# A change to a kernel

A Trainium2 kernel in Tile. Each change is traced through the code before it is run; then its result is given, and at the end why.

## The inputs

From the reference program:

~~~python
D_MODEL = 1024
BATCH = 1
SEQ = 2048
DEPTH = 1
DEC_BATCH = 1
DEC_SEQ = 32
PAST_LEN = 2048
CHUNK = 64
W_A = D_MODEL // 4
W_B = D_MODEL // 4
W_C = D_MODEL // 4
W_D = D_MODEL // 4
MIX_WIDTH = W_A + W_B + W_C + W_D
POOL_WINDOWS = (2, 4, 8, 16)
N_POOL = 4
POOL_GW = W_A // N_POOL
POOL_HIST = 15
H_B = 4
DH_B = W_B // H_B
BAND_CHUNKS = 8
ATTN_WINDOW = BAND_CHUNKS * CHUNK
REL_CLIP = 256
H_C = 4
DK_C = W_C // H_C
DV_C = W_C // H_C
CONV_W = 4
QKV_C = 3 * W_C
H_D = 4
DK_D = W_D // (2 * H_D)
DV_D = W_D // H_D
WK_D = H_D * DK_D
GLA_RANK = 16
GLA_GATE_NORM = 16.0
D_FF = 4 * D_MODEL
EPS = 1e-6
NEG_INF = -1e30
PROJ_SIZES = (W_A, 3 * W_B, QKV_C, W_C, H_C, H_C, WK_D, WK_D, W_D, W_D, GLA_RANK)
IN_COLS = W_A + 3 * W_B + QKV_C + W_C + 2 * H_C + 2 * WK_D + 2 * W_D + GLA_RANK
kernel_name = 'hybrid_streaming_encoder_step'
_drawn_inputs = setup_inputs
def setup_inputs(seed: int = 0) -> dict:
    key = jax.random.key(seed)
    ks = jax.random.split(key, 32)
    f32 = jnp.float32
    def nrm(i, shape, scale):
        return scale * jax.random.normal(ks[i], shape, f32)
    l_b = min(ATTN_WINDOW, PAST_LEN)
    dt = jnp.exp(jax.random.uniform(ks[20], (DEPTH, H_C), f32, math.log(1e-3), math.log(1e-1)))
    return {
        'x_prompt': nrm(0, (BATCH, SEQ, D_MODEL), 1.0),
        'x_sample': nrm(1, (DEC_BATCH, DEC_SEQ, D_MODEL), 1.0),
        'cache_pool': nrm(2, (DEPTH, DEC_BATCH, POOL_HIST, W_A), 1.0),
        'cache_attn_k': nrm(3, (DEPTH, DEC_BATCH, H_B, l_b, DH_B), 1.0),
        'cache_attn_v': nrm(4, (DEPTH, DEC_BATCH, H_B, l_b, DH_B), 1.0),
        'state_conv': nrm(5, (DEPTH, DEC_BATCH, CONV_W - 1, QKV_C), 1.0),
        'state_delta': nrm(6, (DEPTH, DEC_BATCH, H_C, DK_C, DV_C), DK_C ** -0.5),
        'state_gla': nrm(7, (DEPTH, DEC_BATCH, H_D, DK_D, DV_D), 1.0),
        'attn_norm_g': 1.0 + nrm(8, (DEPTH, D_MODEL), 0.05),
        'w_in': nrm(9, (DEPTH, D_MODEL, IN_COLS), D_MODEL ** -0.5),
        'pool_w': nrm(10, (DEPTH, N_POOL, POOL_GW, POOL_GW), POOL_GW ** -0.5),
        'pool_scale': 1.0 + nrm(11, (DEPTH, W_A), 0.1),
        'rel_bias': nrm(12, (DEPTH, H_B, 2 * REL_CLIP + 1), 0.5),
        'conv_w': nrm(13, (DEPTH, CONV_W, QKV_C), CONV_W ** -0.5),
        'a_log': jnp.log(jax.random.uniform(ks[14], (DEPTH, H_C), f32, 1.0, 16.0)),
        'dt_bias': dt + jnp.log(-jnp.expm1(-dt)),
        'delta_norm_g': 1.0 + nrm(15, (DEPTH, DV_C), 0.05),
        'gla_w_gk': nrm(16, (DEPTH, GLA_RANK, WK_D), GLA_RANK ** -0.5),
        'gla_b_gk': nrm(17, (DEPTH, WK_D), 0.1),
        'gla_norm_g': 1.0 + nrm(18, (DEPTH, DV_D), 0.05),
        'w_out': nrm(19, (DEPTH, MIX_WIDTH, D_MODEL), MIX_WIDTH ** -0.5),
        'mlp_norm_g': 1.0 + nrm(21, (DEPTH, D_MODEL), 0.05),
        'w_up': nrm(22, (DEPTH, D_MODEL, D_FF), D_MODEL ** -0.5),
        'w_down': nrm(23, (DEPTH, D_FF, D_MODEL), 0.5 * D_FF ** -0.5),
        'final_norm_g': 1.0 + nrm(24, (D_MODEL,), 0.05),
    }
def setup_inputs(seed=0):
    import zlib
    import numpy as np
    out = dict(_drawn_inputs(seed))
    spreads = {}
    factors = {'rel_bias': 3.312,
     'delta_norm_g': 4.427,
     'gla_norm_g': 4.211,
     'pool_scale': 2.687,
     'mlp_norm_g': 3.393}
    for name, (base, spread) in spreads.items():
        noise = np.random.default_rng([zlib.crc32(name.encode()), seed]).standard_normal(out[name].shape)
        drawn = base * np.exp(spread * noise) if base else spread * noise
        out[name] = jnp.asarray(drawn.astype(out[name].dtype))
    for name, factor in factors.items():
        out[name] = (out[name] * factor).astype(out[name].dtype)
    return out
~~~

## The kernel

This version passes the check below. Parts that the changes do not touch are left out, as marked.

~~~python
import math
from contextlib import ExitStack
import numpy as np
import concourse.bass as bass
import concourse.tile as tile
from concourse import mybir
F32 = mybir.dt.float32
F32R = mybir.dt.float32r
BF16 = mybir.dt.bfloat16
U8 = mybir.dt.uint8
AF = mybir.ActivationFunctionType
ALU = mybir.AluOpType
AX = mybir.AxisListType
PSUM = bass.MemoryType.PSUM
DRAM = bass.MemoryType.DRAM
P = 128
D = 1024
SEQ = 2048
NS = 32
NBLK = 4
# ... lines 21 to 31 left out
def _consts():
# ... lines 33 to 50 left out
    put("inv16", 1.0 / np.minimum(win[:, :, None], np.arange(1, 17)[None, None, :]))
    put("chunk", (p[:, None] // 64) == np.arange(2)[None, :])
    put("hm", (p[:, None] // 32) == np.arange(4)[None, :])
    put("par", ((p[:, None] // 32) % 2) == np.arange(2)[None, :])
# ... lines 55 to 60 stand in the diff
        kw = {} if bufs is None else {"bufs": bufs}
        self.t = pool.tile(shape, F32, name=f"{tag}_{k.uid()}", tag=tag, **kw)
        self.done = set()
        self.last = None
    def mm(self, out, r0, m, lhsT, rhs, bank=0):
        qs = {(bank, q) for q in range(r0 // 32, (r0 + m + 31) // 32)}
        have = qs & self.done
        assert not have or have == qs
        self.done |= qs
        return self.order(self.k.nc.tensor.matmul(out, lhsT, rhs, start=not have, stop=True, skip_group_check=True))
    def tr(self, out, src, n):
        return self.order(self.k.nc.tensor.transpose(out, src, self.k.c["ident"][:n, :n]))
    def order(self, ins):
        if self.last is not None:
            self.k.tc.add_manual_dep(
                ins.ins, self.last.ins.name,
                mybir.DependencyInfo(mybir.DependencyClass.NoSync, mybir.DependencyReason.DATA),
                reason="order in a bank")
        self.last = ins
        return ins
def bc(ap, shape):
    return ap.broadcast_to(shape)
class K:
    def __init__(self, tc, a):
        self.tc, self.nc, self.a = tc, tc.nc, a
        self.n = 0
# ... lines 87 to 93 stand in the diff
        return self.n
    def spawn(self, gen, must=True):
        w = next(gen, None)
        if w is not None:
            self.jobs.append([gen, w, must])
    def tick(self):
        for j in list(self.jobs):
            j[1] -= 1
            if j[1] <= 0:
                w = next(j[0], None)
                if w is None:
                    self.jobs.remove(j)
                else:
                    j[1] = w
    def drain(self, all=False):
        while any(j[2] or all for j in self.jobs):
            self.tick()
    def store(self, dst, src, wait=2, key=None):
        self.todo[key] = self.todo.get(key, 0) + 1
        def later():
            yield wait
            self.nc.scalar.dma_start(dst, src)
            self.todo[key] -= 1
        self.spawn(later())
    def ready(self, *keys):
        return all(k in self.done and not self.todo.get(k) for k in keys)
    def setup(self, ctx):
        nc, tc, a = self.nc, self.tc, self.a
        nc.scalar.preload_act_table_set("natural_log_exp_and_others")
        cp = ctx.enter_context(tc.tile_pool(name="cst", bufs=1))
        self.cp = cp
        self.dp = ctx.enter_context(tc.tile_pool(name="dram", bufs=1, space=DRAM))
        self.x2d = self.dp.tile([SEQ + NS, D], F32, name="x2d", tag="x2d")
# ... lines 127 to 139 left out
        self.ld = pool("ld", 4)
# ... lines 141 to 174 left out
    def bias(self):
# ... lines 176 to 190 left out
        for h in range(4):
            src = flat[h, 127:127 + 767 * P].rearrange("(p n) -> p n", n=767)[:, 0:640]
            nc.sync.dma_start(nb[:, h], src)
        nc.gpsimd.memset(nb[0:64, :, 576:640], BIG)
        nc.gpsimd.memset(nb[64:128, :, 0:64], BIG)
        self.done.add("st")
    def rstd(self, x, n):
        nc = self.nc
        j = self.sgt(528).bitcast(BF16)[:, 0:D]
        s = self.nk.tile([P, 1], F32, name="ss", tag="ss", bufs=4)
# ... lines 201 to 204 left out
    def split(self, hi, lo, src, scale=None, eng=None):
        nc = self.nc
        if scale is None:
            nc.scalar.copy(hi, src)
            (eng or nc.vector).tensor_tensor(lo, src, hi.bitcast(F32), ALU.subtract)
        else:
            nc.scalar.activation(hi, src, AF.Copy, scale=scale)
            nc.vector.scalar_tensor_tensor(lo, src, scale, hi.bitcast(F32), ALU.mult, ALU.subtract)
    def wtile(self):
        return self.wt.tile([P, 4 * 280], F32R, name="wt", tag="wt")
    def wdma(self, src, ncols):
        out = []
        for q in range(2):
            raw = self.ld.tile([P, 4 * 280], F32, name="ldt", tag="ld")[:, 0:4 * ncols]
# ... lines 219 to 244 stand in the diff
        w = sum(ns)
        for k2 in range(4):
            ps = PT(self, pool, [P, 512], tag)
# ... lines 248 to 253 left out
            for kk in range(2):
                k = 2 * k2 + kk
                self.split(dst[:, k, 0, o:o + w], dst[:, k, 1, o:o + w], ps.t[:, kk * w:kk * w + w], g[:, k:k + 1])
            yield 0.5 * len(ns)
    def xrows(self, b, u):
        if u == 0:
            xs = [self.ld.tile([P, 4 * 280], F32, name="xt", tag="ld")[:, 0:D] for _ in range(2)]
# ... lines 261 to 263 left out
        for z, x in enumerate(xs):
            self.nc.sync.dma_start(x, self.a["x_prompt_t"][2 * b + u][:, 4 * z:4 * z + 4, :])
        return xs
    def xnorm(self, b, xs, n):
        nc = self.nc
        add = nc.vector
        acc = None
        for x in xs:
            for z in range(0, 4, 2):
                sq = self.sgt()[:, 0:2 * n].rearrange("p (k n) -> p k n", k=2)
                nc.scalar.activation(sq, x[:, z:z + 2], AF.Square)
                if acc is None:
                    acc = sq
                else:
                    add.tensor_tensor(acc, acc, sq, ALU.add)
        f = acc[:, 0]
        add.tensor_tensor(f, f, acc[:, 1], ALU.add)
        yield 4
        ps = self.aux()
        ps.mm(ps.t[:, 0:n], 0, P, self.c["ones"], f)
        nc.scalar.activation(f, ps.t[:, 0:n], AF.Ln, bias=self.eps, scale=1.0 / D)
        nc.scalar.activation(f, f, AF.Exp, scale=-0.5)
        for x in xs:
            if b:
                nc.gpsimd.tensor_tensor(x, x, bc(f.unsqueeze(1), [P, 4, n]), ALU.mult)
            else:
                for z in range(4):
                    nc.vector.tensor_tensor(x[:, z], x[:, z], f, ALU.mult)
    def xsplit(self, xs, o, n):
        hT = self.hT.rearrange("p (k z n) -> p k z n", k=8, z=2)
        for k in range(8):
            self.split(hT[:, k, 0, o:o + n], hT[:, k, 1, o:o + n], xs[k // 4][:, k % 4], self.ag[:, k:k + 1])
    def gemm_fm(self, w, ct, hT, b, odd, halves):
        cs = slice(128 * ct, 128 * ct + 128)
        if b:
            ps = PT(self, self.pg, [P, 512], "g")
            for ts in (slice(0, 256), slice(256, 512)) if halves else (slice(0, 512),):
                for k in range(8):
                    hi, lo = w[k]
# ... lines 303 to 312 stand in the diff
            pt = [(S, S.t[:, 0:256], 0), (S, S.t[:, 512:800], 1)]
        else:
            pt = [(q, q.t[:, 0:w], 0) for w, q in ((256, PT(self, self.pg, [P, 512], "g")), (288, PT(self, self.pg, [P, 512], "g")))]
        for z, (q, t, bank) in enumerate(pt):
            ts = slice(256 * z, 256 + 288 * z)
            for k in range(8):
                hi, lo = w[k]
# ... lines 320 to 327 stand in the diff
        ps = PT(self, self.pg, [P, 512], "g")
        for k in range(8):
            hi, lo = w[k]
# ... lines 331 to 336 stand in the diff
            return self.wk.tile([P, 48], F32, name="sgs", tag="sgs", bufs=8)[:, 0:min(w, 48)]
        return self.wk.tile([P, 528], F32, name="sg", tag="sg", bufs=self.nsg)[:, 0:w]
    def aux(self):
        return PT(self, self.pa, [P, 512], "a")
    def spill_fm(self, seg, b, idx, src, n, key):
# ... lines 342 to 344 left out
        self.store(dst, src.rearrange("p (t w) -> p t w", w=w), key=(key, seg, b))
    def spill_tm(self, seg, t, idx, src, m, key):
        self.store(self.tmd[seg][t, 0:m, idx, :], src, key=(key, seg, t // 4))
    def conv(self, pieces, n, ct, tail, newtail):
        nc = self.nc
        w = self.cw
        acc = self.sgt(n=n)[:, :n]
        hist = tail[:, ct]
        for z, (ps, o, m) in enumerate(pieces):
            nc.vector.tensor_scalar_mul(acc[:, o:o + m], ps[:, :m], w[:, ct, 3:4])
            for j in (2, 1, 0):
                s = 3 - j
                nc.vector.scalar_tensor_tensor(acc[:, o + s:o + m], ps[:, 0:m - s], w[:, ct, j:j + 1], acc[:, o + s:o + m], ALU.mult, ALU.add)
                nc.vector.scalar_tensor_tensor(acc[:, o:o + s], hist[:, 3 - s:3], w[:, ct, j:j + 1], acc[:, o:o + s], ALU.mult, ALU.add)
            hist = newtail[:, ct] if z + 1 == len(pieces) else self.wk.tile([P, 3], F32, name="pt3", tag="pt3", bufs=2)
            nc.vector.tensor_copy(hist, ps[:, m - 3:m])
        e = self.sgt(n=n)[:, :n]
        nc.scalar.activation(e, acc, AF.Exp, scale=-1.0)
        nc.scalar.activation(e, e, AF.Ln, bias=self.one)
        nc.scalar.activation(e, e, AF.Exp, scale=-1.0)
        nc.gpsimd.tensor_tensor(acc, acc, e, ALU.mult)
        return acc
    def l2(self, seg, b, x, ct, n):
        nc = self.nc
        sq = self.sgt(n=n)[:, :n]
        nc.scalar.activation(sq, x, AF.Square)
        yield 4
        ps = self.aux()
        ps.mm(ps.t[:, :n], 0, P, self.c["bones"], sq)
        nc.scalar.activation(sq, ps.t[:, :n], AF.Ln, bias=self.eps)
        nc.scalar.activation(sq, sq, AF.Exp, scale=-0.5)
        nc.vector.scalar_tensor_tensor(x, x, 0.125 if ct < 2 else 1.0, sq, ALU.mult, ALU.mult)
        self.spill_fm(seg, b, 6 + ct, x, n, "c")
    def silu_tm(self, ps, g, m):
        nc = self.nc
        t = self.sgt()
        x, e = t[:m, 0:256], t[:m, 256:512]
        nc.scalar.activation(e, ps, AF.Exp, scale=-1.0)
        nc.vector.tensor_tensor(x.rearrange("p (h d) -> p h d", d=64), ps.rearrange("p (h d) -> p h d", d=64),
                                bc(g[:m].unsqueeze(1), [m, 4, 64]), ALU.mult)
# ... lines 385 to 388 left out
    def stage_in(self, b):
        nc, a = self.nc, self.a
# ... lines 391 to 397 stand in the diff
            raws = self.wdma(src[0], 256)
            self.xnext2 = self.xrows(0, 1)
            xs = self.tl.tile([P, D], F32, name="x0", tag="lc", bufs=1)[:, 0:8 * NS].rearrange("p (k n) -> p k n", k=8)
            xs = [xs[:, 0:4], xs[:, 4:8]]
            for z in range(2):
                nc.sync.dma_start(xs[z], a["x_sample_t"][:, 4 * z:4 * z + 4])
# ... lines 404 to 410 stand in the diff
                next(g)
        ws = {0: self.wnext}
        for seg, n in segs:
            abl[seg] = self.res.tile([P, max(1, n // 128), 24], F32, name="abl", tag=f"abl{seg}")
            tail[seg] = self.res.tile([P, 6, 3], F32, name="tail", tag=f"tail{seg}", bufs=2)
        ptail[0] = self.z3 if b == 0 else self.tail
        if b == 0:
            hist, hc = self.sgt(), (self.sgt(), self.sgt())
            nc.sync.dma_start(hist[0:15, 0:256], a["cache_pool"])
            for z in range(2):
                nc.sync.dma_start(hc[z][0:3, 0:384], a["state_conv"][:, 384 * z:384 * z + 384])
            ptail[1] = self.res.tile([P, 6, 3], F32, name="stail", tag="tail1", bufs=2)
            uh = self.res.tile([P, 2, 16], F32, name="uhs", tag="uh", bufs=2)
            def history():
                yield 1
                ps = self.aux()
                for q in range(2):
                    ps.tr(ps.t[:, 16 * q:16 * q + 15], hist[0:15, 128 * q:128 * q + 128], 15)
# ... lines 429 to 434 left out
        def sink_c(piece):
            def f(seg, n, ct, pieces):
                c6 = 2 * (piece - 3) + ct
                x = self.conv(pieces, n, c6, ptail[seg], tail[seg])
# ... lines 439 to 448 left out
        def sink_u(seg, n, ct, pieces):
            for ps, o, m in pieces:
                nc.scalar.copy(ua[seg][:, ct, 16 + o:16 + o + m], ps[:, :m])
        def sink_fm(idx, scales, key):
            def f(seg, n, ct, pieces):
                x = self.sgt(n=n)[:, :n]
                for ps, o, m in pieces:
                    if scales[ct] is None:
                        nc.vector.tensor_copy(x[:, o:o + m], ps[:, :m])
                    else:
                        nc.scalar.mul(x[:, o:o + m], ps[:, :m], scales[ct])
                self.spill_fm(seg, b, idx + ct, x, n, key)
            return f
        def sink_tm(idx, eng, key):
            def f(seg, i, t, m, ps):
                x = self.sgt()[:m, 0:256]
                (nc.scalar.copy if eng else nc.vector.tensor_copy)(x, ps[:m, 0:256])
                self.spill_tm(seg, t, idx, x, m, key)
            return f
        sinks = {("fm", 3): sink_c(3), ("fm", 4): sink_c(4), ("fm", 5): sink_c(5), ("zab", 0): sink_z,
                 ("tm", 0): sink_tm(0, 1, "a"), ("fm", 1): sink_fm(2, (-0.125, -0.125), "a"), ("fm", 2): sink_fm(4, (None, None), "a"),
                 ("tm", 1): sink_tm(2, 0, "g"), ("tm", 2): sink_g, ("fm", 6): sink_fm(12, (32 ** -0.5, None), "g"), ("fm", 0): sink_u}
        nfm = 0
        last = len(order) - 1
        ends = {m: max(order.index(k) for k in ks) for m, ks in (("z", [("zab", 0)]), ("a", [("tm", 0), ("fm", 1), ("fm", 2)]),
                                                                ("g", [("tm", 1), ("tm", 2), ("fm", 6)]))}
# ... lines 475 to 481 stand in the diff
                    norms = [self.xnorm(b + 1, self.xnext, 256)]
                    self.spawn(norms[0])
                elif z == last:
# ... lines 485 to 491 stand in the diff
                    ua[seg] = self.res.tile([P, 2, 16 + n], F32, name="ua", tag=f"ua{seg}")
                    if seg == 1:
# ... lines 494 to 498 left out
            if key[0] == "fm":
                gs = []
                for ct in range(2):
                    nfm += 1
                    gs.append(self.gemm_fm(w, ct, hT, b, nfm % 2 and ("a", 0, 0) not in self.done, z == 0))
                if z == 0:
                    for g in gs:
                        if b == 0 and g is gs[1]:
                            for n in norms:
# ... lines 508 to 525 stand in the diff
                                    pass
                                self.xsplit((self.xnext, self.xnext2)[i - 2], (0, 256)[i - 2], 256)
            for mark, e in ends.items():
                if z == e:
                    for seg, n in segs:
                        self.done.add((mark, seg, b))
            if key[0] == "zab":
                self.tail = tail[0]
                for seg, n in segs:
                    self.decay(seg, b, abl[seg], n)
                    self.spawn(self.gla_pre(seg, b, abl[seg], n))
                def pre_jobs():
                    while any(self.todo.get(("c", seg, b)) for seg, _ in segs):
                        yield 1
                    yield from self.delta_pre(b)
                self.spawn(pre_jobs())
            if key == ("fm", 0):
                for seg, n in segs:
                    if seg == 0 and b + 1 < NBLK:
                        self.uh = self.res.tile([P, 2, 16], F32, name="uh", tag="uh", bufs=2)
                        nc.vector.tensor_copy(self.uh, ua[0][:, :, n:n + 16])
                    self.spawn(self.pool_mix(seg, b, ua[seg], n, seg == 0 and b == 0), False)
        for seg, n in segs:
            if seg == 1:
                self.spawn(self.rows_out(ua[1], tail[1], n, a["o_pool_s"], a["o_conv_s"]), False)
            elif b == NBLK - 1:
                self.spawn(self.rows_out(ua[0], tail[0], n, a["o_pool_p"], a["o_conv_p"]), False)
    def pool_mix(self, seg, b, ua, n, first):
# ... lines 554 to 556 left out
        for q in range(2):
            u = ua[:, q]
            s2 = self.sgt(w=528, n=n)
            s4 = self.sgt(w=528, n=n)
            g.tensor_tensor(s2[:, 1:L], u[:, 1:L], u[:, 0:L - 1], ALU.add)
            if q == 0:
                g.tensor_tensor(s4[64:, 3:L], s2[64:, 3:L], s2[64:, 1:L - 2], ALU.add)
                g.tensor_copy(s4[:64, 16:L], s2[:64, 16:L])
            else:
                g.tensor_tensor(s4[:, 3:L], s2[:, 3:L], s2[:, 1:L - 2], ALU.add)
                g.tensor_tensor(s2[:, 7:L], s4[:, 7:L], s4[:, 3:L - 4], ALU.add)
                g.tensor_tensor(s4[64:, 16:L], s2[64:, 16:L], s2[64:, 8:L - 8], ALU.add)
# ... lines 569 to 609 left out
        S.done = set()
# ... lines 611 to 624 left out
        return self.wk.tile([P, 256], F32, name="sqo", tag="sqo", bufs=3)
# ... lines 626 to 685 left out
        ps = self.aux()
# ... lines 687 to 692 left out
    def decay(self, seg, b, z, n):
# ... lines 694 to 697 left out
        g, be, e = t[:m, :, 0:4], t[:m, :, 4:8], t[:m, :, 8:12]
# ... lines 699 to 710 left out
    def delta_pre(self, b):
        nc = self.nc
        v, wk, C = nc.vector, self.dk, self.c
# ... lines 714 to 718 left out
        def load(seg, T, t, m, cs, nch):
            c = self.tl.tile([P, 6, P], F32, name="lc", tag="lc", bufs=1, padded_shape=[P, 8, P])
            nc.sync.dma_start(c[:, :, :m], self.fmd[seg][T, :, 6:12, 0:m])
            return c
        def sums(seg, T, t, m, cs, nch):
            g = self.gb[seg][b][0][:, t]
            gt = wk.tile([P, 4, P], F32, name="gt", tag="gt")
            nc.gpsimd.tensor_tensor(gt[:m, :, :m], bc(g.unsqueeze(2), [m, 4, m]), bc(C["triu"][:m, :m].unsqueeze(1), [m, 4, m]), ALU.mult)
            return gt
        nxt = sums(*ent[0])
        c = load(*ent[0])
        yield 1
        for z, (seg, T, t, m, cs, nch) in enumerate(ent):
            chs = [slice(64 * q, 64 * q + cs) for q in range(nch)]
            g, be, egl = (x[:, t] for x in self.gb[seg][b])
# ... lines 734 to 741 left out
            dec = wk.tile([P, 4, 64], F32, name="dec", tag="dec")
            for q, ch in enumerate(chs):
                v.tensor_tensor(dec[ch, :, :cs], pbv[ch, :, 64 * q:64 * q + cs], bc(G[ch].unsqueeze(2), [cs, 4, cs]), ALU.subtract)
            eg = wk.tile([P, 2, P], F32, name="eg", tag="eg")
            for rr in range(2):
                nc.scalar.activation(eg[64 * rr:64 * rr + 64, :, :m], pbv[64 * rr:64 * rr + 64, rr::2, :m], AF.Exp)
            v.scalar_tensor_tensor(dec[:m, :, :cs], dec[:m, :, :cs], 0.0, bc(C["maskT"][:m, :cs].unsqueeze(1), [m, 4, cs]), ALU.min, ALU.add)
            nc.scalar.activation(dec[:m, :, :cs], dec[:m, :, :cs], AF.Exp)
            nc.gpsimd.tensor_copy(egl.rearrange("p (c h) -> p h c", c=2)[:, :, 0:nch], eg[:, :, cs - 1:m:cs])
            db = wk.tile([P, 4, 64], F32, name="db", tag="db")
            nc.gpsimd.tensor_tensor(db[:m, :, :cs], dec[:m, :, :cs], bc(be.unsqueeze(2), [m, 4, cs]), ALU.mult)
            qke = wk.tile([P, 4, P], F32, name="qke", tag="qke")
            nc.gpsimd.tensor_tensor(qke[:, 0:2, :m], c[:, 0:2, :m], eg[:, :, :m], ALU.mult)
            nc.gpsimd.tensor_tensor(qke[:, 2:4, :m], c[:, 2:4, :m], eg[:, :, :m], ALU.mult)
            self.store(self.fmd[seg][T, :, 15:19, 0:m], qke[:, :, :m], key=("d", seg, b))
            if z + 1 < len(ent):
                nxt = sums(*ent[z + 1])
            yield 1
            kvq = wk.tile([P, 3, 4, 64], F32, name="kvq", tag="kvq", padded_shape=[P, 4, 4, 64])
            at = wk.tile([P, 4, 64], F32, name="at", **({"tag": "at", "bufs": 4} if seg == 0 else {"tag": "U"}))
            if cs < 64:
                v.memset(kvq[:m, 2], 0.0)
            for rr in range(2):
# ... lines 765 to 773 left out
                v.tensor_tensor(kvq[:m, 2, rr::2, :cs], pv[:m, 0, :, :cs], dec[:m, rr::2, :cs], ALU.mult)
                v.tensor_tensor(at[:m, rr::2, :cs], pv[:m, 1, :, :cs], db[:m, rr::2, :cs], ALU.mult)
                if rr == 0:
                    v.tensor_tensor(kvq[:m, 0], h4(pq.t[:m, 256:512]), bc(dec[:m, :, cs - 1:cs], [m, 4, 64]), ALU.mult)
                else:
                    nc.scalar.copy(kvq[:m, 1], h4(pq.t[:m, 256:512]))
            self.store(self.tmd[seg][T, 0:m, 4:7, :], kvq[:m].rearrange("p x h j -> p x (h j)"), key=("d", seg, b))
# ... lines 781 to 784 left out
            ats.append(at)
            if z + 1 < len(ent):
                c = load(*ent[z + 1])
# ... lines 788 to 817 left out
        for z, (seg, T, t, m, cs, nch) in enumerate(ent):
            U = wk.tile([P, 4, 64], F32, name="U", tag="U")
# ... lines 820 to 840 left out
        for seg in {e[0] for e in ent}:
            self.done.add(("d", seg, b))
    def load_delta(self, seg, t, n):
# ... lines 844 to 846 left out
        tk = self.tl.tile([P, 5, 4, 64], F32, name="ltk", tag="ltk")
# ... lines 848 to 850 left out
    def delta(self, seg, tiles, nch, cs):
        nxt = self.load_delta(seg, tiles[0], nch * cs)
        yield
        for t in tiles:
            cur = nxt
            if t != tiles[-1]:
                nxt = self.load_delta(seg, t + 1, nch * cs)
            yield from self.delta_tile(seg, t, nch, cs, *cur)
    def delta_tile(self, seg, t, nch, cs, qke, tk):
# ... lines 860 to 862 left out
        v, wk = nc.vector, self.dc
        qe, ke = qke[:, 0:2], qke[:, 2:4]
        kd, vt, qk, U = (tk[:, z] for z in range(4))
        be, egl = (x[:, t % 4] for x in self.gb[seg][t // 4][1:3])
# ... lines 867 to 942 left out
        wk = self.gk
# ... lines 944 to 988 left out
    def gla(self, seg, tiles, nch, cs):
        nc = self.nc
        st = self.sg[seg]
        v, wk, C = nc.vector, self.gk, self.c
# ... lines 993 to 1055 left out
        for seg in range(2):
# ... lines 1057 to 1077 left out
        ps = self.aux()
# ... lines 1079 to 1093 left out
        ps = self.aux()
# ... lines 1095 to 1106 left out
    def out_proj(self, groups):
        nc, a = self.nc, self.a
        free = [self.hT[:, 2048 * z:2048 * z + 2048].rearrange("p (k z n) -> p k z n", k=8, z=2) for z in range(4)]
        queue = [t for g in groups for t in g]
        place = {}
        def load():
# ... lines 1113 to 1115 left out
            m, seg, q, _, _ = self.out_tile(t)
# ... lines 1117 to 1119 left out
            y = self.ld.tile([P, 4 * 280], F32, name="yt", tag="ld")
            yv = y[:, 0:8 * m].rearrange("p (k w) -> p k w", k=8)
            nc.sync.dma_start(yv, self.mixd[seg][q, :, :, 0:m])
            h = free.pop(0) if t < 16 else self.hT[:, 8192:].rearrange("p (k z n) -> p k z n", k=8, z=2)
            self.split(h[:, :, 0, 0:m], h[:, :, 1, 0:m], yv)
            place[t] = h
        def xload(q, t):
            m, seg, _, src, _ = self.out_tile(t)
            xr = self.xr.tile([P, 256], F32, name="xr", tag="xr")
            nc.sync.dma_start(xr[:m], src[:, 256 * q:256 * q + 256])
            return xr
        parts = [(g, q) for z, g in enumerate(groups) for q in (range(4), range(3, -1, -1))[z % 2]]
        units = [(z, t) for z, (g, q) in enumerate(parts) for t in g]
        new = lambda z: not z or parts[z][1] != parts[z - 1][1]
        wn = self.wload(a["w_o"][0], 256)
        for _ in groups[0]:
            load()
        nxt = xload(parts[0][1], units[0][1])
        for n, (z, t) in enumerate(units):
            g, q = parts[z]
            while t not in place:
                load()
                if t not in place:
                    yield 1.3
            if t == g[0] and new(z):
                w = wn
                ahead = next((y for y in range(z + 1, len(parts)) if new(y)), None)
                self.last_part = ahead is None
                wn = None if ahead is None else self.wload(a["w_o"][parts[ahead][1]], 256)
            xr = nxt
            if n + 1 < len(units):
# ... lines 1151 to 1171 stand in the diff
                if not work:
                    continue
                live = True
# ... lines 1175 to 1178 left out
                st[1] += (2.6 if w is None else w) * rate
                while st[1] >= 1.0 and work:
                    st[1] -= 1.0
                    if next(g, g) is g:
                        work.pop(0)
                        if not work or not work[0][0]():
                            break
# ... lines 1186 to 1189 left out
    def phase1(self):
        nc, tc, a = self.nc, self.tc, self.a
        self.right = ExitStack()
        pool = lambda n, b: self.right.enter_context(tc.tile_pool(name=n, bufs=b, side="right"))
        big, self.xr = pool("big", 1), pool("xr", 2)
        hT = big.tile([P, 8 * 2 * 544], F32R, name="hT", tag="hT")
        self.hT = hT
        with ExitStack() as ctx:
            pool = lambda n, b, **kw: ctx.enter_context(tc.tile_pool(name=n, bufs=b, **kw))
# ... lines 1199 to 1210 left out
            self.fmd = [self.dp.tile([nt, P, 19, w], F32, name=f"fmd{q}", tag=f"fmd{q}") for q, (nt, w) in enumerate(((16, P), (1, NS)))]
            self.tmd = [self.dp.tile([nt, w, 8, 256], F32, name=f"tmd{q}", tag=f"tmd{q}") for q, (nt, w) in enumerate(((16, P), (1, NS)))]
            self.mixd = [self.dp.tile([nt, P, 8, w], F32, name=f"mixd{q}", tag=f"mixd{q}") for q, (nt, w) in enumerate(((16, P), (1, NS)))]
# ... lines 1214 to 1217 left out
            def fill():
                for b in range(NBLK):
                    for z, w in enumerate(self.stage_in(b)):
# ... lines 1221 to 1225 left out
                yield from self.out_proj([[0, 1, 2, 3, 16], range(4, 8), range(8, 12), range(12, 15), [15]])
            def sample_delta():
                yield from self.delta(1, [0], 1, 32)
                self.delta_out(1, a["o_delta_s"])
# ... lines 1230 to 1245 stand in the diff
            self.delta_out(0, a["o_delta_p"])
            self.gla_out(0, a["o_gla_p"])
    def mlp_prep(self, blk, hT, pool, tag, psum, ptag, acc=None):
        nc = self.nc
        rows = self.mlp_rows(blk)
        def rows_in(g0):
            xs = []
            for z, (r, m) in list(enumerate(rows))[g0:g0 + 2]:
                x = pool.tile([P, 4 * 280], F32, name="xp", tag=tag)[:, 0:D]
                if acc is None:
                    nc.sync.dma_start(x[:m], self.x2d[r:r + m])
                    src = x
                else:
                    src = acc[z]
                s = self.rstd(src[:m], m)
                if acc is None and z % 2:
                    nc.gpsimd.tensor_scalar(x[:m], src[:m], s[:m], None, ALU.mult)
                else:
                    nc.vector.tensor_scalar(x[:m], src[:m], s[:m], None, ALU.mult)
                xs.append(x)
# ... lines 1266 to 1268 left out
        for g0 in range(0, len(rows), 2):
# ... lines 1270 to 1272 left out
            yield from self.xtrans(xs, [m for _, m in rows[g0:g0 + 2]], hT, 128 * g0, self.mg, psum, ptag)
    def mlp_rows(self, blk):
        return [(1024 * blk + 128 * i, 128) for i in range(8)] + ([(SEQ, NS)] if blk else [])
    def mlp_acc(self, blk, acc):
        for i, (r, m) in enumerate(self.mlp_rows(blk)):
            x = (self.ac if m == 128 else self.ac8).tile([P, D], F32, name="acc", tag=f"acc{i}")
            if m == 128:
                self.nc.sync.dma_start(x[:m], self.x2d[r:r + m])
            acc.append(x)
            yield
    def final(self, x, r, m):
        nc, a = self.nc, self.a
        s = self.rstd(x[:m], m)
        nc.vector.scalar_tensor_tensor(x[:m], x[:m], s[:m], self.fg[:m], ALU.mult, ALU.mult)
        self.store(a["o_y_p"][r:r + m] if r < SEQ else a["o_y_s"], x[:m], 5 if r < SEQ // 2 else 1)
    def phase2(self):
        nc, tc, a = self.nc, self.tc, self.a
        with ExitStack() as ctx:
            pool = lambda n, b, **kw: ctx.enter_context(tc.tile_pool(name=n, bufs=b, **kw))
# ... lines 1292 to 1297 left out
            def weights(src, shape):
                raw = self.ld.tile([P, 4 * 280], F32, name="wur", tag="ld")[:, 0:D]
                hi, lo = wtile(), wtile()
                view = (lambda x: x.rearrange("p (k f) -> p k f", k=8)) if shape else (lambda x: x)
                nc.sync.dma_start(view(raw), src)
                self.split(hi, lo, raw)
                return view(hi), view(lo)
# ... lines 1305 to 1309 left out
            hT = self.h2.tile([P, 8, 2, 1056], F32R, name="h2T", tag="h2T")
            with tc.tile_pool(name="xp", bufs=3, **early) as xp, tc.tile_pool(name="pt", bufs=4, space=PSUM) as pt:
                acc = []
                load = self.mlp_acc(0, acc)
                prep = self.mlp_prep(0, hT, xp, "xp", pt, "t", acc)
                first = []
# ... lines 1316 to 1326 stand in the diff
            self.right.close()
            self.fg = pool("fgp", 1).tile([P, D], F32, name="fg", tag="fg")
            nc.sync.dma_start(self.fg, bc(a["final_g"], [P, D]))
# ... lines 1330 to 1335 left out
            def mlp_up(f, hT, ntok):
                hi, lo = first.pop() if first else weights(a["w_up"][f], True)
                self.tick()
# ... lines 1339 to 1341 left out
                for ch in range(nch):
                    ts = slice(cw * ch, cw * ch + cw)
                    ps = PT(self, pu, [P, 512], "u")
                    for k in range(8):
                        ps.mm(ps.t[:, :cw], 0, P, hi[:, k], hT[:, k, 0, ts])
                        ps.mm(ps.t[:, :cw], 0, P, hi[:, k], hT[:, k, 1, ts])
                        ps.mm(ps.t[:, :cw], 0, P, lo[:, k], hT[:, k, 0, ts])
# ... lines 1349 to 1351 left out
                    n = min(ts.stop, 1024) - ts.start
                    hi_, lo_ = u[:, ts], u[:, 1088 + ts.start:1088 + ts.start + n]
                    nc.scalar.copy(hi_, rr[:, :cw])
# ... lines 1355 to 1358 left out
            def mlp_down(f2, us, acc, rows, side=None):
                ws = [weights(a["w_down"][128 * f:128 * f + 128], False) for f in (2 * f2, 2 * f2 + 1)]
                for i, (row, m) in enumerate(rows):
                    ts = slice(128 * i, 128 * i + m)
# ... lines 1363 to 1385 left out
                    if f2 == 15:
                        if m != 128:
                            self.fold(acc[i], row, m, pdn)
                        self.final(acc[i], row, m)
            for blk in range(2):
                rows = self.mlp_rows(blk)
                ntok = sum(m for _, m in rows)
                side = None
                us = None
                for f2 in range(17):
                    nxt = [mlp_up(f, hT, ntok) for f in (2 * f2, 2 * f2 + 1)] if f2 < 16 else None
                    if f2 == 15 and blk == 0:
                        hT = self.h2.tile([P, 8, 2, 1056], F32R, name="h2T", tag="h2T")
                        side = self.mlp_prep(1, hT, self.ld, "ld", pu, "u")
                        next(side)
                    if f2 == 1 and blk:
                        self.drain(True)
                        acc = []
                        for _ in self.mlp_acc(1, acc):
                            pass
                    if us is not None:
                        mlp_down(f2 - 1, us, acc, rows, side)
                    us = nxt
                for _ in side or ():
                    pass
            self.drain(True)
    def fold(self, x, row, m, pool):
        nc = self.nc
        res = self.ld.tile([P, 4 * 280], F32, name="rs", tag="ld")[:, 0:D]
        nc.sync.dma_start(res[:m], self.x2d[row:row + m])
        for half in range(2):
            cs = slice(512 * half, 512 * half + 512)
            ps = PT(self, pool, [P, 512], "d")
            ps.mm(ps.t[:m], 0, m, self.c["fold"][:2 * m, :m], x[:2 * m, cs])
            nc.vector.tensor_tensor(x[:m, cs], res[:m, cs], ps.t[:m], ALU.add)
def build(tc, a):
    with ExitStack() as ctx:
        ctx.enter_context(tc.manual_schedule(engines={mybir.EngineType.PE, mybir.EngineType.SP}))
        k = K(tc, a)
        k.setup(ctx)
        k.phase1()
        k.phase2()
OUTS = [("o_y_p", (SEQ, D)), ("o_y_s", (NS, D)), ("o_pool_p", (15, 256)), ("o_k_p", (4, 512, 64)), ("o_v_p", (4, 512, 64)),
# ... lines 1429 to 1432 left out
def layout(inputs):
# ... lines 1434 to 1437 left out
    fm = [w[:, 0:256], w[:, 256:512], w[:, 512:768], w[:, 1024:1280], w[:, 1280:1536], w[:, 1536:1792], w[:, 2056:2312]]
    tm = [w[:, 768:1024], w[:, 2312:2568], w[:, 2568:2824]]
    return {
# ... lines 1441 to 1448 left out
        "w_fm": np.stack([tiles(c) for c in fm]), "w_tm": np.stack([tiles(c) for c in tm]),
# ... lines 1450 to 1469 left out
~~~

## The check

Each version is built for the chip and then run in the instruction-level simulator with its race detector on. The run must end, and the outputs must be finite and agree with the reference within bounds. A version can fail by a data race, a semaphore race, a deadlock, NaN or inf, wrong values, a read of memory that it has not written, or a refusal by the build. The simulator fills memory that was never written with NaN and refuses most reads of bytes that still belong to an earlier tile. Tile gives a tile its slot at its first write; tiles of one tag take their slots in the order in which the code first writes them, while other ready work may be reordered; a deadlock over slots is found when the kernel is built.

## Change 1, to the kernel above

~~~diff
--- before.py
+++ after.py
@@ -55,6 +55,7 @@
     put("fold", (p[:, None] % 32) == np.arange(32)[None, :])
     return c
 ORDER = [("fm", 3), ("fm", 4), ("fm", 5), ("zab", 0), ("fm", 0), ("tm", 0), ("fm", 1), ("fm", 2), ("tm", 1), ("fm", 6), ("tm", 2)]
+ORDER0 = [("tm", 0), ("fm", 3), ("fm", 0), ("fm", 4), ("zab", 0), ("fm", 5), ("fm", 1), ("fm", 2), ("tm", 1), ("fm", 6), ("tm", 2)]
 class PT:
     def __init__(self, k, pool, shape, tag, bufs=None):
         self.k = k
@@ -87,7 +88,6 @@
         self.jobs = []
         self.nsg = 6
         self.todo = {}
-        self.kept = {}
         self.done = set()
     def uid(self):
         self.n += 1
@@ -219,26 +219,16 @@
             self.nc.sync.dma_start(raw, src[:, 4 * q:4 * q + 4, :])
             out.append(raw)
         return out
-    def wload(self, src, ncols, raws=None, keep=None):
+    def wload(self, src, ncols, raws=None):
         out = []
-        again = keep in self.kept
-        if keep is not None and not again:
-            self.kept[keep] = self.dp.tile([2, 2, P, 4 * 280], F32, name=f"wk{keep}", tag=f"wk{keep}")
         for q in range(2):
+            if raws is None:
+                raw = self.ld.tile([P, 4 * 280], F32, name="ldt", tag="ld")[:, 0:4 * ncols]
+                self.nc.sync.dma_start(raw, src[:, 4 * q:4 * q + 4, :])
+            else:
+                raw = raws[q]
             hi, lo = (t[:, 0:4 * ncols] for t in (self.wtile(), self.wtile()))
-            if again:
-                for z, t in enumerate((hi, lo)):
-                    self.nc.gpsimd.dma_start(t, self.kept[keep][q, z, :, 0:4 * ncols])
-            else:
-                if raws is None:
-                    raw = self.ld.tile([P, 4 * 280], F32, name="ldt", tag="ld")[:, 0:4 * ncols]
-                    self.nc.sync.dma_start(raw, src[:, 4 * q:4 * q + 4, :])
-                else:
-                    raw = raws[q]
-                self.split(hi, lo, raw)
-                if keep is not None:
-                    for z, t in enumerate((hi, lo)):
-                        self.store(self.kept[keep][q, z, :, 0:4 * ncols], t.bitcast(F32), 3)
+            self.split(hi, lo, raw)
             out.append((hi.rearrange("p (k n) -> p k n", k=4), lo.rearrange("p (k n) -> p k n", k=4)))
         return [(out[k // 4][0][:, k % 4], out[k // 4][1][:, k % 4]) for k in range(8)]
     def xtrans(self, xs, ns, dst, o, g, pool, tag):
@@ -303,10 +293,10 @@
                     ps.mm(ps.t[:, ts], 0, P, hi[:, cs], hT[:, k, 0, ts])
                     ps.mm(ps.t[:, ts], 0, P, hi[:, cs], hT[:, k, 1, ts])
                     ps.mm(ps.t[:, ts], 0, P, lo[:, cs], hT[:, k, 0, ts])
-                    if k == 3 and not halves:
-                        yield 2.6
+                    if k % 2 and k < 7 and not halves or k == 3 and halves:
+                        yield 1.3
                 if halves and ts.start == 0:
-                    yield 2.6
+                    yield None
             return [(0, 512, [(ps.t, 0, 512)])]
         if odd:
             S = PT(self, self.ps, [P, 1024], "s")
@@ -320,8 +310,12 @@
                 q.mm(t, 0, P, hi[:, cs], hT[:, k, 0, ts], bank=bank)
                 q.mm(t, 0, P, hi[:, cs], hT[:, k, 1, ts], bank=bank)
                 q.mm(t, 0, P, lo[:, cs], hT[:, k, 0, ts], bank=bank)
+                if k == 3:
+                    yield 1.3
             if z == 0:
-                yield 2.7
+                yield 1.3
+                if halves:
+                    yield None
         t0, t1 = pt[0][1], pt[1][1]
         return [(0, 512, [(t0, 0, 256), (t1[:, 0:256], 256, 256)]), (1, NS, [(t1[:, 256:288], 0, NS)])]
     def gemm_tm(self, w, hT, o, m, ncols):
@@ -331,6 +325,8 @@
             ps.mm(ps.t[:m, :ncols], 0, m, hT[:, k, 0, o:o + m], hi)
             ps.mm(ps.t[:m, :ncols], 0, m, hT[:, k, 0, o:o + m], lo)
             ps.mm(ps.t[:m, :ncols], 0, m, hT[:, k, 1, o:o + m], hi)
+            if k == 3:
+                yield 1.3
         return ps.t
     def sgt(self, w=512, n=512):
         if n <= NS:
@@ -391,7 +387,7 @@
         segs = [(0, 512)] + ([(1, NS)] if b == 0 else [])
         ua, abl, tail, ptail = {}, {}, {}, {}
         hT = self.hT.rearrange("p (k z n) -> p k z n", k=8, z=2)
-        order = ORDER
+        order = ORDER0 if b == 0 else ORDER
         src = [a["w_zab"] if k == "zab" else a["w_" + k][z] for k, z in order]
         ncols = lambda z: 280 if order[z][0] == "zab" else 256
         if b == 0:
@@ -404,7 +400,7 @@
             for _ in self.xnorm(0, self.xnext, 256):
                 pass
             self.xsplit(self.xnext, 0, 256)
-            self.wnext = self.wload(src[0], 256, raws, keep=0)
+            self.wnext = self.wload(src[0], 256, raws)
             self.late()
             norms = [self.xnorm(0, self.xnext2, 256), self.xnorm(0, xs, NS)]
             for g in norms:
@@ -475,7 +471,7 @@
         for z, key in enumerate(order):
             w = ws.pop(z)
             if z < last:
-                ws[z + 1] = self.wload(src[z + 1], ncols(z + 1), keep=z + 1)
+                ws[z + 1] = self.wload(src[z + 1], ncols(z + 1))
             if b + 1 < NBLK:
                 if z == last - 1:
                     self.xnext = self.xrows(b + 1, 0)
@@ -485,7 +481,7 @@
                     self.xnext2 = self.xrows(b + 1, 1)
                     norms.append(self.xnorm(b + 1, self.xnext2, 256))
                     self.spawn(norms[1])
-                    self.wnext = self.wload(src[0], 256, keep=0)
+                    self.wnext = self.wload(src[0], 256)
             sink = sinks[key]
             if key == ("fm", 0):
                 for seg, n in segs:
@@ -508,18 +504,23 @@
                                 next(n, None)
                             self.xsplit(self.xnext2, 256, 256)
                             self.xsplit(xs, 512, NS)
-                        yield next(g)
+                        for w_ in g:
+                            if w_ is None:
+                                break
+                            yield w_
+                        yield 1.3
                 for ct in range(2):
                     out = yield from gs[ct]
                     for seg, n, pieces in out:
                         sink(seg, n, ct, pieces)
-                    yield 2.6
+                    yield 1.3
             else:
                 for seg, n in segs[::-1]:
                     for i in range(max(1, n // 128)):
                         m = min(n, 128)
-                        sink(seg, i, 4 * b + i, m, self.gemm_tm(w, hT, 512 * seg + 128 * i, m, ncols(z)))
-                        yield 2.6
+                        ps = yield from self.gemm_tm(w, hT, 512 * seg + 128 * i, m, ncols(z))
+                        sink(seg, i, 4 * b + i, m, ps)
+                        yield 1.3
                         if z == last and b + 1 < NBLK and seg == 0:
                             if i > 1:
                                 for _ in norms[i - 2]:
@@ -1151,21 +1152,25 @@
                 y, u = units[n + 1]
                 nxt = xload(parts[y][1], u)
             m, seg, _, _, row = self.out_tile(t)
-            ps = self.gemm_tm(w, place[t], 0, m, 256)
+            ps = yield from self.gemm_tm(w, place[t], 0, m, 256)
             nc.vector.tensor_tensor(xr[:m], xr[:m], ps[:m, 0:256], ALU.add)
             self.store(self.x2d[row:row + m, 256 * q:256 * q + 256], xr[:m], 1)
             if z % 4 == 3 and t < 16:
                 free.append(place[t])
             load()
-            yield 2.6
+            yield 1.3
     def drive(self, fill, lanes):
         state = [[list(l), 0.0] for l in lanes]
         live = True
+        tk = 0.0
         while live:
             w = next(fill, None) if fill is not None else None
             if w is None:
                 fill = None
-            self.tick()
+            tk += 2.6 if w is None else w
+            if tk > 2.0:
+                tk = 0.0
+                self.tick()
             live = False
             for st in state:
                 work = st[0]
@@ -1230,16 +1235,16 @@
             def sample_gla():
                 yield from self.gla(1, [0], 1, 32)
                 self.gla_out(1, a["o_gla_s"])
-            U = 128.0
-            LP = 1.0
+            U = 126.0
+            LP = 1.15
             al = [(lambda: self.ready("st", ("a", 1, 0)), self.attn_sample(), 16 / 30)]
             dl = [(lambda: self.ready("st", ("d", 1, 0), ("z", 1, 0)), sample_delta(), 4 / 12)]
             gl = [(lambda: self.ready("st", ("gd", 1, 0), ("g", 1, 0)), sample_gla(), 6 / 12)]
             for b in range(NBLK):
                 ts = list(range(4 * b, 4 * b + 4))
                 al.append((lambda b=b: self.ready(("a", 0, b)), self.attn(ts), 50 / U * (LP if b == NBLK - 1 else 1.0)))
-                dl.append((lambda b=b: self.ready(("d", 0, b), ("z", 0, b)), self.delta(0, ts, 2, 64), 26 / U * (1.2 if b == NBLK - 1 else 1.0)))
-                gl.append((lambda b=b: self.ready(("gd", 0, b), ("g", 0, b)), self.gla(0, ts, 2, 64), 23 / U * (1.2 if b == NBLK - 1 else 1.0)))
+                dl.append((lambda b=b: self.ready(("d", 0, b), ("z", 0, b)), self.delta(0, ts, 2, 64), 26 / U * (1.3 if b == NBLK - 1 else 1.0)))
+                gl.append((lambda b=b: self.ready(("gd", 0, b), ("g", 0, b)), self.gla(0, ts, 2, 64), 23 / U * (1.3 if b == NBLK - 1 else 1.0)))
             self.fill = fill()
             self.drive(self.fill, [dl, al, gl])
             self.drain(True)
@@ -1316,11 +1321,11 @@
                 for z, _ in enumerate(self.fill):
                     if self.last_part and not first:
                         first.append(weights(a["w_up"][0], True))
-                    for _ in range(2):
-                        next(load, None)
-                    for _ in range(1 if z == 1 else 2 if z > 2 else 0):
+                    next(load, None)
+                    if z == 2 or z > 5:
                         next(prep, None)
-                    self.tick()
+                    if z % 2:
+                        self.tick()
                 for _ in prep:
                     self.tick()
                 self.drain(True)
~~~

### Trace

1. The diff, hunk by hunk.
- `ORDER0` is added: block 0 starts with `("tm", 0)`, has `("fm", 0)` third, `("zab", 0)` fifth and `("fm", 5)` sixth.
- `self.kept` is dropped. `wload` loses `keep`, so split weights are no longer stored in DRAM tiles `wk*` or reloaded by gpsimd; tags `ld` and `wt` stay.
- `gemm_fm` yields more often, and a `yield None` marks the half-way point when `halves` is set.
- `gemm_tm` becomes a generator (one PSUM tile, tag `g`, held over a yield).
- `stage_in` takes `order = ORDER0 if b == 0 else ORDER`.
- Three `wload` calls lose `keep`; the one for the next block still passes `src[0]`.
- The `z == 0` loop over `gs` consumes `g` up to the `None`; yields become 1.3; the tm branch uses `yield from`.
- `out_proj` follows; `drive` ticks only when `tk > 2.0`.
- `U`, `LP` and rates change; `phase2` paces `load`, `prep` and `tick` differently.

2. `wload`. With `raws is None` it allocates two `ld` tiles, loads them, then splits into `hi` and `lo`; with `raws` it uses the tiles from `wdma`. This is the former first-use path without the stores. Are readers of `kept` left over? Printed uses are all in removed lines, and the calls in `out_proj` never passed `keep`. The stores read `t` later and are gone together with their reloads, so no wait is orphaned. Closed.

3. `gemm_tm` as a generator. Callers: `stage_in` and `out_proj`, both `yield from`, so the return value `ps.t` arrives. The matmul group is a `PT`: `start=not have` is set on the first write of a bank and quadrant only, and each `PT` has its own PSUM tile. The Trainium skill (PSUM) says `first_mm` clears the bits of the bank in the written quadrants; other lanes' matmuls between k=3 and k=4 go to other tiles, and two live tiles never share a bank. The partial sum survives the yield. Closed.

4. The `yield None` protocol in `gemm_fm`. For b > 0 with `halves`, the first pass (columns 0..255) yields 1.3 at k=3, then None. The loop `for w_ in g: if w_ is None: break` stops there, and a `for` that breaks leaves a named generator open. Afterwards `out = yield from gs[ct]` resumes the second half and takes its return. No stray None reaches `drive`, which would otherwise set `fill = None`. Closed for b > 0, where order[0] is `("fm", 3)`.

5. Block 0's start. Before the loop the printed lines do `self.xsplit(self.xnext, 0, 256)`, filling `hT` columns 0..255 for all 8 k and both z. Then `norms = [self.xnorm(0, self.xnext2, 256), self.xnorm(0, xs, NS)]` and one `next(g)` each: that runs the squares up to `yield 4`, and no scaling. Who writes `hT` columns 256..543? The two lines `self.xsplit(self.xnext2, 256, 256)` and `self.xsplit(xs, 512, NS)`.

6. Where do those two lines stand? Under `if key[0] == "fm":`, then `if z == 0:`, then `if b == 0 and g is gs[1]:`. In the old order z=0 was `("fm", 3)`, so the branch was taken, with the first halves of both GEMMs reading only columns 0..255 before it. With `ORDER0`, at b=0 and z=0 the key is `("tm", 0)`: `key[0] == "fm"` is false. At z=1 the key is `("fm", 3)` but `z == 0` is false. So for block 0 the pair is never reached, on any trip z=0..10.

7. Could another line write these columns in time? The tm branch has `self.xsplit((self.xnext, self.xnext2)[i - 2], (0, 256)[i - 2], 256)`, but under `z == last`, b=0's final piece, with the next block's rows; it comes after all of block 0's reads and never touches 512..543. `fill` iterates `stage_in` for each block and then runs `out_proj`. The lines between `norms` and the GEMM calls are in the hunks or concern `ua`. `out_proj` rewrites `hT` only after the blocks. Nothing printed fills the columns.

8. First trip by hand, b=0, z=0, `("tm", 0)`: `for seg, n in segs[::-1]` takes seg 1 first, n=32, m=32. `gemm_tm(w, hT, 512, 32, 256)` reads `hT[:, 0, 0, 512:544]` as the stationary operand in its very first matmul. `hT` has a slot, since columns 0..255 were written, so the tile itself is placed; these 32 columns have had no write. Seg 0 then goes i=0,1 (columns 0..255, sound) and i=2,3 (256..511, unwritten). With unwritten memory filled with NaN, the product is NaN in `tmd` index 0, and onward. The fault depends on no timing: no write of these columns stands before the read in the code.

9. Next block's first weights. At b=0, z==last: `self.wnext = self.wload(src[0], 256)`. `src` follows `ORDER0`, so `src[0]` is `a["w_tm"][0]`. Block 1 does `ws = {0: self.wnext}` and uses it for `ORDER[0] = ("fm", 3)`, whose weights are `w_fm[3]`. Both are 256 columns, so no shape check catches it: wrong convolution channels in block 1. Blocks 2 and 3 load `ORDER`'s own `src[0]` and are right. A second certain fault, wrong values only, met later.

10. `zab` before `("fm", 5)` in block 0. `pre_jobs` waits while `self.todo.get(("c", seg, b))` is nonzero, then runs `delta_pre`, whose `load` reads `fmd[seg][T, :, 6:12]`. Indices 10 and 11 come from piece 5, which is emitted one piece later than `zab`. `todo` counts only stores already queued, so once piece 4's stores drain, the wait passes without piece 5's. Whether ticks get there first depends on pacing: `c` is loaded at the ticks after `zab`, while piece 5 needs several GEMM yields before its spill. An early read of unwritten DRAM is likely, but it follows step 8.

11. Remaining pacing. `drive` accumulates 1.3 per yield, so `tk` reaches 2.6 at every second yield and ticks then. In `phase2`, `load` and `prep` advance fewer times per iteration; `for _ in prep` finishes `prep`, while the rest of `load` is not in the printed lines. The relation to `acc` there cannot be settled, and it lies behind the earlier failure.

12. Weighing. Step 8 comes first and is certain: the opening matmul of `("tm", 0)` reads `hT` columns 512..543 with no prior write, because both `xsplit` calls hang on an `fm` key at z=0. Step 9 is certain but later; step 10 is probable and later. The simulator may report the event as NaN from the fill, yet the event itself is a read of never-written memory. The forecast is a failure by that read.

Verdict before the run: it reads memory that it has not written, or goes out of bounds (chance of passing: 2 in 100).

### Result

The version read memory that it had not written, or went out of bounds.

~~~text
RuntimeError: Attempt to read data for sbuf tensor hT_88 (id: 9) accessed memory that's uninitialized
~~~

## Why change 1 failed

Another version passed the same check. Against the failing version (the hunks that bear on the fault; 10 others are left out):

~~~diff
--- before.py
+++ after.py
@@ -54,8 +54,7 @@
     put("par", ((p[:, None] // 32) % 2) == np.arange(2)[None, :])
     put("fold", (p[:, None] % 32) == np.arange(32)[None, :])
     return c
-ORDER = [("fm", 3), ("fm", 4), ("fm", 5), ("zab", 0), ("fm", 0), ("tm", 0), ("fm", 1), ("fm", 2), ("tm", 1), ("fm", 6), ("tm", 2)]
-ORDER0 = [("tm", 0), ("fm", 3), ("fm", 0), ("fm", 4), ("zab", 0), ("fm", 5), ("fm", 1), ("fm", 2), ("tm", 1), ("fm", 6), ("tm", 2)]
+ORDER = [("fm", 3), ("fm", 4), ("fm", 5), ("zab", 0), ("tm", 0), ("fm", 1), ("fm", 2), ("fm", 0), ("tm", 1), ("fm", 6), ("tm", 2)]
 class PT:
     def __init__(self, k, pool, shape, tag, bufs=None):
         self.k = k
@@ -387,7 +385,7 @@
         segs = [(0, 512)] + ([(1, NS)] if b == 0 else [])
         ua, abl, tail, ptail = {}, {}, {}, {}
         hT = self.hT.rearrange("p (k z n) -> p k z n", k=8, z=2)
-        order = ORDER0 if b == 0 else ORDER
+        order = ORDER
         src = [a["w_zab"] if k == "zab" else a["w_" + k][z] for k, z in order]
         ncols = lambda z: 280 if order[z][0] == "zab" else 256
         if b == 0:
~~~

The message names `hT_88`, whose columns are filled in stages. Before block 0's loop only `self.xsplit(self.xnext, 0, 256)` runs, so columns 0..255 are written. Columns 256..543 depend on `self.xsplit(self.xnext2, 256, 256)` and `self.xsplit(xs, 512, NS)`. Both stand inside `if key[0] == "fm":`, then `if z == 0:`, then `if b == 0 and g is gs[1]:`.

`ORDER0` puts `("tm", 0)` at z=0 and `("fm", 3)` at z=1, so no trip of block 0 reaches the pair. The `tm` branch takes `segs[::-1]`, so segment 1 comes first and `gemm_tm(w, hT, 512, 32, 256)` reads `hT[:, 0, 0, 512:544]`, which nothing has written. The message does not name the instruction; this read is the likely one, being the first emitted.

The kernel before the change used `ORDER` in block 0, whose first key is `("fm", 3)`; that protected it.

The repair drops `ORDER0` and sets `order = ORDER`, beginning again with `("fm", 3)`, so both `xsplit` calls run before those columns are read. It also moves `("fm", 0)` behind `("fm", 2)` in `ORDER`, which leaves the first key alone and does not bear on this fault. That is a cure. The deciding rule, write before read, comes from the check and the message. A chip would be harmed too: block 0 would multiply whatever those bytes held (not run).

The trace in hindsight. Steps 5, 6 and 8 decided it: the two `xsplit` calls sit behind an `fm` key at z=0, and the first `tm` matmul reads columns 512..543.

Two details are false, and neither changes the verdict. Step 6 says that the first halves of both GEMMs came before the branch; the branch runs when `g is gs[1]`, ahead of that generator's first matmul, so only the first half of `gs[0]` came before it. Step 7 says that the `xsplit` in the `tm` branch comes after all of block 0's reads; at i=2 it writes columns 0..255 while the GEMM of i=3 has still to read 384..511, so it comes only after the reads of the columns that it writes. The result settles step 12's doubt: the read was refused, so the NaN of step 8 did not get that far.

Step 7's "are in the hunks or concern ua" is too narrow, since printed lines there also set up `abl`, `tail` and the sinks, though none of them writes `hT`. It rested partly on left-out lines too, such as those inside `history` and `sink_c`; the message bears its conclusion out. Step 10's "indices 10 and 11 come from piece 5" also leans on lines left out of `sink_c`.

Step 9's wrong `src[0]` and step 10's early spawn were not run. The passing version has neither: one `ORDER` serves every block, and `("fm", 5)` precedes `("zab", 0)` again.

To carry over. When a change reorders a list that drives a loop, check each initialisation placed under a position and key test, such as `z == 0` inside an `fm` branch, against the new first entry. Check also any prefetch of `src[0]` that a block with another order will consume.
